# A change to a kernel

A Trainium2 kernel in raw Bass. Each change is traced through the code before it is run; then its result is given, and at the end why.

## The inputs

From the reference program:

~~~python
D_MODEL = 1024
BATCH = 1
SEQ = 256
DEPTH = 2
CHUNK = 64
PLE_DIM = 256
EPS = 1e-6
N_EVEN = (DEPTH + 1) // 2
N_ODD = DEPTH // 2
MIX_WIDTH = D_MODEL
A_HEADS = 8
A_HEAD_DIM = MIX_WIDTH // 2 // A_HEADS
A_WIDTH = A_HEADS * A_HEAD_DIM
GMLP_BLOCK = 128
B_WIDTH = MIX_WIDTH - A_WIDTH
CONV_W = 3
AB_IN = 2 * A_WIDTH + 3 * B_WIDTH
C_HEAD_DIM = 128
C_HEADS = D_MODEL // C_HEAD_DIM
C_WIDTH = C_HEADS * C_HEAD_DIM
D_FF = ((8 * D_MODEL // 3 + 127) // 128) * 128
N_EXPERTS = 8
TOP_K = 2
E_FF = 7 * D_MODEL // 2
kernel_name = "hybrid_gmlp_shortconv_hgrn2_moe_trunk"
_drawn_inputs = setup_inputs
def setup_inputs(seed: int = 0) -> dict:
    key = jax.random.key(seed)
    ks = iter(jax.random.split(key, 32))
    f32 = jnp.float32
    def nrm(shape, scale):
        return jax.random.normal(next(ks), shape, f32) * scale
    return {
        "x": nrm((BATCH, SEQ, D_MODEL), 1.0),
        "p": nrm((DEPTH, BATCH, SEQ, PLE_DIM), 1.0),
        "norm_g": 1.0 + nrm((DEPTH, 4, D_MODEL), 0.1),
        "w_in_ab": nrm((N_EVEN, D_MODEL, AB_IN), D_MODEL ** -0.5),
        "a_ln_g": 1.0 + nrm((N_EVEN, A_WIDTH), 0.1),
        "a_ln_b": nrm((N_EVEN, A_WIDTH), 0.1),
        "a_ws": nrm((N_EVEN, A_HEADS, GMLP_BLOCK, GMLP_BLOCK), GMLP_BLOCK ** -0.5),
        "a_bs": 1.0 + nrm((N_EVEN, A_HEADS, GMLP_BLOCK), 0.1),
        "b_conv": nrm((N_EVEN, CONV_W, B_WIDTH), CONV_W ** -0.5),
        "w_out_ab": nrm((N_EVEN, MIX_WIDTH, D_MODEL), MIX_WIDTH ** -0.5),
        "ffn_w_gu": nrm((N_EVEN, D_MODEL, 2 * D_FF), D_MODEL ** -0.5),
        "ffn_w_down": nrm((N_EVEN, D_FF, D_MODEL), D_FF ** -0.5),
        "w_in_c": nrm((N_ODD, D_MODEL, 4 * C_WIDTH), D_MODEL ** -0.5),
        "lb_param": nrm((DEPTH, C_WIDTH), 0.5),
        "c_onorm_g": 1.0 + nrm((N_ODD, C_WIDTH), 0.1),
        "w_out_c": nrm((N_ODD, C_WIDTH, D_MODEL), C_WIDTH ** -0.5),
        "w_router": nrm((N_ODD, D_MODEL, N_EXPERTS), D_MODEL ** -0.5),
        "b_router": nrm((N_ODD, N_EXPERTS), 0.01),
        "e_w_gu": nrm((N_ODD, N_EXPERTS, D_MODEL, 2 * E_FF), D_MODEL ** -0.5),
        "e_w_down": nrm((N_ODD, N_EXPERTS, E_FF, D_MODEL), E_FF ** -0.5),
        "ple_w_proj": nrm((DEPTH, PLE_DIM, D_MODEL), PLE_DIM ** -0.5),
        "ple_w_gate": nrm((DEPTH, D_MODEL, D_MODEL), D_MODEL ** -0.5),
    }
def setup_inputs(seed=0):
    import zlib
    import numpy as np
    out = dict(_drawn_inputs(seed))
    spreads = {}
    factors = {}
    for name, (base, spread) in spreads.items():
        noise = np.random.default_rng([zlib.crc32(name.encode()), seed]).standard_normal(out[name].shape)
        drawn = base * np.exp(spread * noise) if base else spread * noise
        out[name] = __import__('jax').numpy.asarray(drawn.astype(out[name].dtype))
    for name, factor in factors.items():
        out[name] = (out[name] * factor).astype(out[name].dtype)
    return out
~~~

## The kernel

This version passes the check below. Parts that the changes do not touch are left out, as marked.

~~~python
from contextlib import ExitStack
import concourse.bass as bass
from concourse import mybir
ALU = mybir.AluOpType
ACT = mybir.ActivationFunctionType
AXX = mybir.AxisListType.X
F32 = mybir.dt.float32
F32R = mybir.dt.float32r
BF16 = mybir.dt.bfloat16
I32 = mybir.dt.int32
U8 = mybir.dt.uint8
P = 128
RING = 6
# ... lines 14 to 16 left out
N = 512
EPS = 1e-6
V_N00, V_N02, V_N10, V_N12, V_LB0, V_LB1, V_ABS, V_CONV, V_ON, V_COLS = 0, 8, 16, 24, 32, 40, 48, 56, 68, 76
def trunk(nc, x_d, pT_d, columns_d, norm_g, w_in_ab, a_ln_g, a_ln_b, wsT_d, w_out_ab, ffn_w_gu,
          ffn_w_down, w_in_c, c_onorm_g, w_out_c, w_router, b_router, e_w_gu, e_w_down,
          ple_w_proj, ple_w_gate, out_d):
    _, SEQ, D = x_d.shape
    T = SEQ // P
    KT = D // P
    HK = KT // 2
    FF = ffn_w_down.shape[1]
    FB = FF // 256
# ... lines 29 to 37 left out
    HEADS, HD = 8, 128
# ... lines 39 to 41 left out
    G_OUT = G_AB + 2 * 5
    G_FFN = G_OUT + 4
    G_PLE0 = G_FFN + 3 * FB
# ... lines 45 to 47 left out
    assert G_MOE % RING == 0 and ITEM % RING == 0 and G_MOE % RAW == 0
    with ExitStack() as ctx:
        def sb(name, shape, dt=F32):
            return ctx.enter_context(nc.sbuf_tensor(name, shape, dt))
        def sem(name):
            return ctx.enter_context(nc.semaphore(name))
        raw = sb("raw", [P, RAW, GW])
        w_hi = sb("w_hi", [P, RING, GW], F32R)
        w_lo = sb("w_lo", [P, RING, GW], F32R)
# ... lines 57 to 61 left out
        hT_hi = sb("hT_hi", [P, N], F32R)
        hT_lo = sb("hT_lo", [P, N], F32R)
        he = sb("he", [P, MAIN])
        SC = sb("SC", [P, 9 * 1024 + 8])
        ident = sb("ident", [P, P])
        ident16 = sb("ident16", [P, P], BF16)
        ones = sb("ones", [P, P], BF16)
        before = sb("before", [P, P], BF16)
# ... lines 70 to 80 left out
        means = sb("means", [P, 8 * T])
        exponent = sb("exponent", [P, 1])
        rt = sb("rt", [P, 384])
        marks_cur = sb("marks_cur", [P, 4 + 2 * T])
        marks = marks_cur[:, 0:4]
        cur = marks_cur[:, 4:4 + 2 * T].rearrange("p (k t) -> p k t", k=2)
        PS = ctx.enter_context(nc.psum_tensor("PS", [P, 8, N], F32))
        def area(k, n=1):
            return SC[:, 1024 * k:1024 * (k + n)]
        av = area(0).rearrange("p (t n) -> p t n", t=T)
        xb = area(1).rearrange("p (t n) -> p t n", t=T)
        bg = area(2).rearrange("p (t n) -> p t n", t=T)
        wsT = area(4).rearrange("p (h i) -> p h i", h=AH)
        lng = SC[:, 5 * 1024:5 * 1024 + AW]
        lnb = SC[:, 5 * 1024 + AW:6 * 1024]
        vc = area(6).rearrange("p (t n) -> p t n", t=T)
        sq = area(7).rearrange("p (t n) -> p t n", t=T)
        cT = SC[:, 8 * 1024:8 * 1024 + HK * (SEQ + 2)].rearrange("p (k s) -> p k s", k=HK)
        conv = area(5).rearrange("p (k s) -> p k s", k=HK)
        ybT = area(7).rearrange("p (k s) -> p k s", k=HK)
        uu = xn[:, 0, :].rearrange("p (t n) -> p t n", t=T)
        ya = xn[:, 1, :].rearrange("p (t n) -> p t n", t=T)
        yg = (area(5).rearrange("p (c n) -> p c n", c=2), area(8).rearrange("p (c n) -> p c n", c=2))
        PAIRS = (FB - 3) // 2 - 1
        hT_views = tuple(v[:, :].rearrange("p (k c) -> p k c", c=P) for v in (hT_hi, hT_lo))
# ... lines 106 to 111 stand in the diff
        pT_in = SC[:, 4 * 1024 + 512:5 * 1024]
        embeds = (area(6, 2).rearrange("p (t c n) -> p t c n", t=T, c=2),
                  area(0, 2).rearrange("p (t c n) -> p t c n", t=T, c=2))
        yx = xn[:, :, :].rearrange("p t (c n) -> p t c n", c=2)
        qT = area(0, 2).rearrange("p (h s) -> p h s", h=HEADS)
        kT = area(2, 2).rearrange("p (h s) -> p h s", h=HEADS)
        attn = area(4, 2).rearrange("p (h t n) -> p h t n", h=HEADS, t=T)
        attx = area(6).rearrange("p (h n) -> p h n", h=HEADS)
        iv = area(7, 2).rearrange("p (t n) -> p t n", t=T)
        f_nat = area(4, 2).rearrange("p (t n) -> p t n", t=T)
        q_nat = area(7, 2).rearrange("p (t n) -> p t n", t=T)
        fT = xn[:, :, :].rearrange("p t n -> p (t n)").rearrange("p (h s) -> p h s", h=HEADS)
        tot = area(6)
        oo = area(0, 2).rearrange("p (t n) -> p t n", t=T)
        osq = (junk[:, :].bitcast(F32), area(3))
        gg = xn
        x_cols = area(0, 2).rearrange("p (t k c) -> p t k c", t=T, k=KT)
        acc = area(0, 2).rearrange("p (t n) -> p t n", t=T)
        yo = area(0)
        xg_rows = area(1)
        ROWS = 2 * SEQ
        ybuf = nc.dram_tensor("ybuf", [ROWS + P, D], F32).ap()
        xbuf = nc.dram_tensor("xbuf", [SEQ, D], F32).ap()
        spare = seg[:, :, :].rearrange("p k n -> p (k n)").bitcast(F32)
        row = spare[:, 0:T * (ITEMS + 2)].rearrange("p (t j) -> p t j", t=T)
# ... lines 137 to 147 left out
        moved_at = SC[:, 4 * 1024 + T * P + T * P // 2:4 * 1024 + 2 * T * P]
        sel = SC[:, 4 * 1024:4 * 1024 + T * P].rearrange("p (t c) -> p t c", t=T)
        sel16 = SC[:, 4 * 1024 + T * P:4 * 1024 + T * P + T * P // 2].bitcast(BF16).rearrange("p (t c) -> p t c", t=T)
        x_half = [sem(f"x_half{h}") for h in range(2)]
        x_full = sem("x_full1")
        raw_full = [(sem(f"raw_full{i}a"), sem(f"raw_full{i}b")) for i in range(RING)]
        hi_done, lo_done, used = sem("hi_done"), sem("lo_done"), sem("used")
        onorm_full = sem("onorm_full")
        gain_full, gain_free = sem("gain_full"), sem("gain_free")
        columns_full, router_full, ws_full, ln_full, p_full = (
            sem("columns_full"), sem("router_full"), sem("ws_full"), sem("ln_full"), sem("p_full"))
        consts, seg_in = sem("consts"), sem("seg_in")
        s_wsE = sem("wsT_ready")
        columns_by_dve, columns_by_act = sem("columns_by_dve"), sem("columns_by_act")
        wr_scaled, total_done = sem("wr_scaled"), sem("total_done")
        xT_psum, xT_act, xT_ready = sem("xT_psum"), sem("xT_act"), sem("xT_ready")
        xn_ready = sem("xn_ready")
        ss_ready, rstd_ready = sem("ss_ready"), sem("rstd_ready")
        mean_ready, y_rstd_ready = sem("mean_ready"), sem("y_rstd_ready")
        y_squared = sem("y_squared")
        x_ready, y_half = sem("x_ready"), sem("y_half")
        v_gelu, vn_ready, xb_ready, c_ready, bg_ready, u_ready = (
            sem("v_gelu"), sem("vn_ready"), sem("xb_ready"), sem("c_ready"), sem("bg_ready"), sem("u_ready"))
        cT_psum, cT_ready, bgT_psum, yb_ready, gm_done, ya_ready = (
            sem("cT_psum"), sem("cT_ready"), sem("bgT_psum"), sem("yb_ready"), sem("gm_done"), sem("ya_ready"))
        yT_psum, ybT_ready, yb_act, ya_act, yaT_ready = sem("yT_psum"), sem("ybT_ready"), sem("yb_act"), sem("ya_act"), sem("yaT_ready")
# ... lines 174 to 180 stand in the diff
            sem("fT_psum"), sem("fT_act"), sem("k_ready"), sem("qT_psum"), sem("qT_act"))
        qk_ready, at_done, attn_ready, gate_half = sem("qk_ready"), sem("at_done"), sem("attn_ready"), sem("gate_half")
        o_done, o_sq, o_ready = sem("o_done"), sem("o_sq"), sem("o_ready")
        met, fifth_done = sem("met"), sem("fifth_done")
        exp_ask, exp_done = sem("exp_ask"), sem("exp_done")
        lg_done, lg_max, lg_exp, sel_cnt, cnt_done, table_ready = (
            sem("lg_done"), sem("lg_max"), sem("lg_exp"), sem("sel_cnt"), sem("cnt_done"), sem("table_ready"))
        sel_ready, tsel_psum, selT_ready = sem("sel_ready"), sem("tsel_psum"), sem("selT_ready")
        gat_done, xg_act, xg_ready = sem("gathered"), sem("xg_act"), sem("xg_ready")
        ye_rest = sem("ye_rest")
        go_act, go_dve = sem("go_act"), sem("go_dve")
        ye_act, sc_done, acc_done = sem("ye_act"), sem("scattered"), sem("acc_done")
        x_stored, src_ready, x_rows, rows_held = sem("x_stored"), sem("src_ready"), sem("x_rows"), sem("rows_held")
        rows_zero, rows_psum, dst_ready, y_evac, rows_written, y_loaded, y_seen = (
            sem("rows_zero"), sem("rows_psum"), sem("dst_ready"), sem("y_evac"), sem("rows_written"), sem("y_loaded"),
            sem("y_seen"))
        rank_ready, acc_scaled = sem("rank_ready"), sem("acc_scaled")
        dve_step, pool_step = sem("dve_step"), sem("pool_step")
        stored = sem("stored")
        more_raw = [area(k, 2) for k in (2, 5, 7)]
        def raw_slot(g):
            return g % RAW if g < G_MOE else g % RING
        def raw_part(g, s):
            k = raw_slot(g)
            return raw[:, k, s * HW:(s + 1) * HW] if k < RAW else more_raw[k - RAW][:, s * HW:(s + 1) * HW]
        def raw_count(g, turns):
            if g < G_MOE:
                return turns * (16 * RING // RAW) + 16 * (g // RAW + 1)
            return turns * 16 + 16 * ((g - G_MOE) // RING + 1 + (G_MOE // RAW if g % RING < RAW else 0))
# ... lines 210 to 233 left out
        def _(sp):
            def load(g, src, turns=0, first=False):
                back = RAW if g < G_MOE or first else RING
                for s in range(2):
                    part = slice(s * HW, (s + 1) * HW)
                    if g >= RAW:
                        free = lo_done if g < G_MOE or first else used
                        sp.wait_ge(free, turns * 2 * RING + (2 * (g - back) + s + 1))
# ... lines 242 to 261 left out
            with sp.Fori(0, (FB - 1) // 2) as it:
                for j in range(2):
                    load_gu(G_FFN + 2 + 3 * j, 2 * it + j + 1, it)
                    load_down(G_FFN + 4 + 3 * j, 2 * it + j, it)
            load_down(G_PLE0 - 1, FB - 1)
# ... lines 267 to 283 left out
            def unit_gu(g, e, u, turns, first=False):
                for q in range(4):
                    if first and q == RAW:
                        sp.wait_ge(o_ready, T)
                    src = e_w_gu[bass.ds(e, 1), bass.ds(u * 4 + q, 1), :, :]
                    load(g + q, src.rearrange("e g p n -> p (e g n)"), turns, first and q < RAW)
            def unit_down(g, e, u, turns):
                for j in range(2):
                    for s in range(2):
                        src = dn[bass.ds(e, 1), bass.ds(u * (N * D) + (2 * j + s) * P * D, P * D)]
                        sp.wait_ge(used, turns * 2 * RING + (2 * (g + j - RING) + s + 1))
# ... lines 295 to 327 left out
        def _(pool):
# ... lines 329 to 333 left out
            step(pool.memset(ident[:, :], 0.0))
            step(pool.affine_select(out=ident[:, :], in_=ident[:, :], compare_op=ALU.not_equal, fill=1.0, base=0,
# ... lines 336 to 413 left out
            pool.wait_ge(used, last_item * (EU * 2 * RING) + (2 * (G_MOE + ITEM - 4)))
# ... lines 415 to 419 left out
        def _(pe):
# ... lines 421 to 426 left out
            def part(g, s, t, pair, h, first, last):
                for j in (2 * s, 2 * s + 1):
                    r = slice(j * N, (j + 1) * N)
                    tok = slice(t * P, (t + 1) * P)
                    m = split_matmul(PS[:, banks_of[pair][t], :], xT_hi[:, HK * h + j, tok], xT_lo[:, HK * h + j, tok],
                                     w_hi[:, g % RING, r], w_lo[:, g % RING, r],
                                     first and j == 0, last and j == HK - 1)
                return m
            def half_granule(g, pair, h, first, last, turns=0):
                for s in range(2):
                    pe.wait_ge(lo_done, turns * 2 * RING + (2 * g + s + 1))
                    for t in range(T):
                        m = part(g, s, t, pair, h, first, last)
                    m.then_inc(used, 1)
            def seg(g, pair, h, t, first, last, ready=None, closing=False, turns=0):
                if ready is not None:
                    pe.wait_ge(xT_ready, 2 * (ready + t) + h + 1)
                for s in range(2):
                    if t == 0:
                        pe.wait_ge(lo_done, turns * 2 * RING + (2 * g + s + 1))
                    m = part(g, s, t, pair, h, first, last)
                    if t == T - 1:
                        m.then_inc(used, 1)
# ... lines 450 to 452 left out
            def tile_by_tile(granules, ready, turn=(), closing=False, turns=0):
                for t in range(T):
                    for g, pair, h, first, last in granules:
                        if g == granules[-1][0] and t < len(turn):
                            turn[t]()
                        seg(g, pair, h, t, first, last, ready, closing and last, turns)
            def turn_half(src, t, b, final=False):
                for j in range(HK):
                    kt = HK * b + j
                    m = pe.transpose(PS[:, tile_bank(t, final) + b, j * P:(j + 1) * P], src[:, t, kt * P:(kt + 1) * P],
                                     ident[:, :])
# ... lines 464 to 490 left out
            for k in range(HK):
                for t in range(T):
                    c = (k % 2) * SEQ + t * P
                    m = pe.transpose(PS[:, 2 + k // 2, c:c + P], xb[:, t, k * P:(k + 1) * P], ident[:, :])
# ... lines 495 to 498 left out
            for k in range(HK):
                for t in range(T):
                    c = (k % 2) * SEQ + t * P
                    m = pe.transpose(PS[:, 4 + k // 2, c:c + P], bg[:, t, k * P:(k + 1) * P], ident[:, :])
            m.then_inc(bgT_psum, 1)
            half_granule(G_AB + 9, 0, 0, False, True)
            pe.wait_ge(s_wsE, 1)
            pe.wait_ge(vn_ready, 1)
            pe.wait_ge(cT_ready, 1)
            for h in range(AH):
                o = PS[:, 2 + h // 4, (h % 4) * P:(h % 4 + 1) * P].rearrange("p (t d) -> p t d", t=T)
                m = pe.matmul(o, wsT[:, h, :], vc[:, :, h * AD:(h + 1) * AD], start=True, stop=True,
                              skip_group_check=True)
            m.then_inc(gm_done, 1)
            pe.wait_ge(yb_ready, 1)
            seg(G_OUT, OUT, 1, 0, True, False)
            seg(G_OUT + 1, OUT + 1, 1, 0, True, False)
            pe.wait_ge(ya_ready, 1)
            for k in range(HK):
                for t in range(T):
                    c = (k % 2) * SEQ + t * P
                    m = pe.transpose(PS[:, k // 2, c:c + P], ya[:, t, k * P:(k + 1) * P], ident[:, :])
            m.then_inc(yT_psum, 1)
            seg(G_OUT, OUT, 1, 1, True, False)
            pe.wait_ge(yaT_ready, 1)
            seg(G_OUT + 2, OUT, 0, 0, False, True, closing=True)
            seg(G_OUT + 3, OUT + 1, 0, 0, False, True, closing=True)
            seg(G_OUT + 1, OUT + 1, 1, 1, True, False)
            seg(G_OUT + 2, OUT, 0, 1, False, True)
            turn_x(0, 0)
            seg(G_OUT + 3, OUT + 1, 0, 1, False, True)
# ... lines 530 to 543 stand in the diff
                                    w_hi[:, g % RING, w], w_lo[:, g % RING, w], start, stop)
            def down_half(g, r, turns=0, first=False):
                pe.wait_ge(lo_done, turns * 2 * RING + (2 * g + r + 1))
                for c in range(2):
                    for t in range(T):
                        m = down_part(g, r, c, t, first and r == 0, False)
                m.then_inc(used, 1)
            def ffn_down(g, n, turns=0, first=False):
                pe.wait_ge(hT_ready, n)
                for r in range(2):
                    down_half(g, r, turns, first)
            def ffn_last(g, n):
                pe.wait_ge(hT_ready, n)
                pe.wait_ge(lo_done, 2 * g + 2)
                for t in range(T):
                    for c in range(2):
                        for r in range(2):
                            m = down_part(g, r, c, t, False, r == 1, hT_last)
                            if t == T - 1 and c == 1:
                                m.then_inc(used, 1)
                        if not (t == T - 1 and c == 1):
                            m.then_inc(y_half, 1)
            def gu_seg(k, t):
                seg(G_FFN + k, k // 2, k % 2, t, k % 2 == 0, k % 2 == 1, T)
            for k in range(3):
                gu_seg(k, 0)
            turn_x(0, 1)
# ... lines 571 to 587 stand in the diff
            for j in range(2):
                ffn_block(j, PAIRS - 1)
            ffn_block(0, PAIRS)
# ... lines 591 to 597 stand in the diff
                pe.wait_ge(lo_done, turns * 2 * RING + (2 * g + kk + 1))
                for c in range(2):
                    for t in range(T):
                        a_hi, a_lo = (v[:, kk * T + t, :] for v in pT_split[layer])
                        w = slice(kk * D + c * N, kk * D + (c + 1) * N)
                        m = split_matmul(PS[:, embed_banks[layer][2 * c + t], :], a_hi, a_lo,
                                         w_hi[:, g % RING, w], w_lo[:, g % RING, w], kk == 0, kk == 1)
                if counts[kk]:
                    m.then_inc(used, counts[kk])
            def ple_gate(g, stage, xt, following, final, turns=0):
                pair = OUT_FINAL if final else OUT
                tile_by_tile([(g + j, pair + j // 2, j % 2, j % 2 == 0, j % 2 == 1) for j in range(4)],
                             xt, [lambda: turn_x(stage, 1, final)] + following, True, turns)
            pe.wait_ge(pT_ready, 1)
            proj_half(0, G_PLE0, 0)
            turn_x(1, 0)
            proj_half(0, G_PLE0, 1)
            ple_gate(G_PLE0 + 1, 1, 2 * T, [lambda: turn_x(2, 0)], False)
            def proj(n, evac=None):
                c, h = n // 2, n % 2
                if evac:
                    pe.wait_ge(*evac)
                half_granule(G_INC + n, c % 2, h, h == 0, h == 1)
            def proj_part(n, s):
                h = n % 2
# ... lines 623 to 625 left out
                m.then_inc(used, 1)
            def proj_quarter(n, s, t):
# ... lines 628 to 631 left out
                if t == T - 1:
                    m.then_inc(used, 1)
            def turn_heads(src, signal):
                for hd in range(HEADS):
                    for t in range(T):
                        c = (hd % 2) * SEQ + t * P
                        m = pe.transpose(PS[:, 4 + hd // 2, c:c + P], src[:, t, hd * P:(hd + 1) * P], ident[:, :])
# ... lines 639 to 776 left out
            def turn_xg(n):
                pe.wait_ge(x_rows, n * 16)
                for k in range(KT):
                    m = pe.transpose(PS[:, 6 + k // HK, (k % HK) * P:(k % HK) * P + CAP], xg_rows[0:CAP, k * P:(k + 1) * P],
                                     ident[0:CAP, 0:CAP])
# ... lines 782 to 799 left out
            def unit_gu(g, turns, sides=(0, 1), quarters=False):
                for side in sides:
                    for k in range(KT):
# ... lines 803 to 810 left out
                        if j % 2:
                            m.then_inc(used, 1)
            def unit_turn(n):
                pe.wait_ge(h_ready, n)
                for b in range(3):
                    for a in range(0, P, 32):
                        m = pe.matmul(PS[a:a + 32, 2, b * P:(b + 1) * P], hh[:, b * P + a:b * P + a + 32], ident[:, :],
                                      start=True, stop=True, skip_group_check=True)
                m.then_inc(hT_psum, 1)
# ... lines 820 to 826 left out
            def unit_down(g, n, turns, first=False):
                pe.wait_ge(hT_ready, n)
                for j in range(2):
                    for r in range(2):
                        landed(g + j, r, turns)
                        for c in range(2):
                            m = down_round(g, j, r, c, first and j == 0 and r == 0, True)
                        m.then_inc(used, 1)
            def last_down(g, n, turns):
                pe.wait_ge(hT_ready, n)
                for j, r, c in ((0, 0, 0), (0, 0, 1), (0, 1, 0), (0, 1, 1), (1, 0, 0), (1, 1, 0), (1, 0, 1), (1, 1, 1)):
# ... lines 838 to 840 left out
                    if c == 1:
                        m.then_inc(used, 1)
                    elif j == 1 and r == 1:
                        m.then_inc(y_half, 1)
            def item(i, last, first=False):
                if first:
                    pe.wait_ge(silu_done, FB + 1)
                    unit_gu(G_MOE + 4, 0, (0,))
                    unit_turn(FB + 1)
# ... lines 850 to 858 left out
                unit_down(G_MOE + 8, i * EU + (FB + 1), i * EU, True)
                unit_turn(i * EU + (FB + 2))
                if not last:
                    turn_xg(i + 1)
                with pe.Fori(1, EU - 1 if last else EU) as u:
# ... lines 864 to 866 left out
                    unit_down(G_MOE + 8, i * EU + u + (FB + 1), i * EU + u)
                    unit_turn(i * EU + u + (FB + 2))
                if last:
# ... lines 870 to 872 left out
                    last_down(G_MOE + ITEM - 2, i * EU + (FB + EU), i * EU)
# ... lines 874 to 906 left out
        def _(act):
            def hi(g, turns=0):
                for s in range(2):
                    part = slice(s * HW, (s + 1) * HW)
                    if g >= RING:
                        act.wait_ge(used, turns * 2 * RING + (2 * (g - RING) + s + 1))
                    act.wait_ge(raw_full[raw_slot(g)][s], raw_count(g, turns))
                    act.activation(w_hi[:, g % RING, part], raw_part(g, s), ACT.Copy).then_inc(hi_done, 1)
            def product(g, turns=0):
                act.wait_ge(used, turns * 2 * RING + 2 * g)
# ... lines 917 to 919 left out
            def xT_half(t, n, v, b, final=False):
                act.wait_ge(xT_psum, 2 * T * n + 2 * t + b + 1)
                if v is None:
                    act.activation(xT_hi[:, HK * b:HK * (b + 1), t * P:(t + 1) * P],
                                   PS[:, tile_bank(t, final) + b, :].rearrange("p (k c) -> p k c", k=HK),
                                   ACT.Copy).then_inc(xT_act, 1)
                    return
                for j in range(HK):
                    kt, src = HK * b + j, PS[:, tile_bank(t, final) + b, j * P:(j + 1) * P]
                    m = act.activation(xT_hi[:, kt, t * P:(t + 1) * P], src, ACT.Copy,
# ... lines 930 to 953 left out
            act.activation(sg[:, 0:1], ones[:, 0:1], ACT.Copy)
# ... lines 955 to 962 left out
            for k in range(KT):
                m = act.activation(wr[:, k, :], wr[:, k, :], ACT.Copy, scale=vcol[:, V_N12 + k:V_N12 + k + 1])
# ... lines 965 to 972 left out
            by_tile(xb, PS[:, 2:4, :], ACT.Copy, 0, xb_ready)
            his(9, 12)
            product(G_AB + 8)
            by_tile(bg, PS[:, 6:8, :], ACT.Copy, 0, bg_ready)
            act.wait_ge(cT_psum, 1)
            act.activation(cT[:, :, 2:SEQ + 2], PS[:, 2:4, :].rearrange("p b (k s) -> p (b k) s", k=2),
                           ACT.Copy).then_inc(cT_ready, 1)
            hi(12)
            product(G_AB + 9)
            act.wait_ge(ybT_ready, 1)
            act.activation(xT_hi[:, HK:KT, :], ybT, ACT.Copy).then_inc(yb_act, 1)
            product(G_AB + 10)
            by_tile(uu, PS[:, 0:2, :], ACT.Gelu_apprx_tanh, 0, u_ready)
            hi(13)
            act.wait_ge(yT_psum, 1)
            act.activation(xT_hi[:, 0:HK, :], PS[:, 0:2, :].rearrange("p b (k s) -> p (b k) s", k=2),
                           ACT.Copy).then_inc(ya_act, 1)
            his(14, 16)
            for c in range(2):
                act.wait_ge(y_half, Y_OUT + c + 1)
                square_psum(0, c)
            his(16, 18)
            xT(0, 1, V_N02)
            for c in range(2):
                product(G_OUT + 3 + c)
                square_psum(1, c)
            square_x(0)
            his(18, 20)
            xT(1, 1, V_N02)
            square_x(1)
            def silu(b):
                for t in range(T):
# ... lines 1005 to 1029 stand in the diff
                product(G_FFN + 10 + 3 * j, it)
                silu(3 + j)
                hi(29 + 3 * j, it)
# ... lines 1033 to 1044 stand in the diff
            def gate(t, c, final=False):
                act.activation(embeds[1 if final else 0][:, t, c, :], PS[:, tile_bank(t, final) + c, :], ACT.Sigmoid).then_inc(gate_act, 1)
            product(G_PLE0 - 2)
            pT(1)
            for c in range(2):
                act.wait_ge(y_half, Y_FFN + c + 1)
                square_psum(0, c)
            act.wait_ge(y_half, Y_FFN + 3)
            square_psum(1, 0)
            product(G_PLE0)
            square_psum(1, 1)
            xT(0, 2, None)
            his(51, 52)
            product(G_PLE0 + 1)
            xT(1, 2, None)
            his(52, 54)
            for t in range(T):
                if t:
                    his(54, 56)
                for c in range(2):
                    if t == 0:
                        act.wait_ge(y_half, Y_PLE0 + c + 1)
                    else:
                        product(G_PLE0 + 3 + 2 * c)
                    gate(t, c)
# ... lines 1070 to 1074 left out
            by_tile(f_nat[:, :, 0:N], PS[:, 0:2, :], ACT.Copy, 2, f_evac)
            his(59, 61)
            product(G_INC + 4)
            by_tile(f_nat[:, :, N:D], PS[:, 2:4, :], ACT.Copy, 2, f_evac)
            his(61, 62)
            product(G_INC + 6)
            by_tile(q_nat[:, :, 0:N], PS[:, 0:2, :], ACT.Copy, 2, q_evac)
# ... lines 1082 to 1087 left out
            by_tile(q_nat[:, :, N:D], PS[:, 2:4, :], ACT.Copy, 2, q_evac)
# ... lines 1089 to 1095 left out
            by_tile(iv[:, :, 0:N], PS[:, 0:2, :], ACT.Copy, 2, i_evac)
            hi(67)
            product(G_INC + 12)
            by_tile(iv[:, :, N:D], PS[:, 2:4, :], ACT.Copy, 2, i_evac)
            act.wait_ge(at_done, 6)
            act.wait_ge(met, 1)
            for a in range(0, P, 32):
                c = a // 2
                m = act.activation(attn[a:a + 16, :, :, a + 16:a + 32].rearrange("p h t n -> p (h t) n"),
                                   PS[a:a + 16, level_bank(5):level_bank(5) + 2, :].rearrange(
                                       "p b (g n) -> p (b g) n", n=P // 2)[:, :, c:c + 16], ACT.Copy)
# ... lines 1107 to 1109 left out
            for a in range(0, P, P // 2):
                c = a // 2
                act.activation(attn[a:a + 32, :, :, a + 32:a + 64].rearrange("p h t n -> p (h t) n"),
                               PS[a:a + 32, level_bank(6):level_bank(6) + 2, :].rearrange(
                                   "p b (g n) -> p (b g) n", n=P // 2)[:, :, c:c + 32], ACT.Copy)
            act.wait_ge(at_done, 8)
            act.activation(attn[0:P // 2, :, :, P // 2:P].rearrange("p h t n -> p (h t) n"),
                           PS[0:P // 2, level_bank(7):level_bank(7) + 2, :].rearrange("p b (g n) -> p (b g) n", n=P // 2),
                           ACT.Copy).then_inc(attn_ready, 1)
# ... lines 1119 to 1138 left out
            def x_columns(t):
                act.wait_ge(xT_psum, 2 * T * 5 + 2 * t + 2)
                act.activation(x_cols[:, t, HK:KT, :],
                               PS[:, tile_bank(t, False) + 1, :].rearrange("p (k c) -> p k c", k=HK), ACT.Copy).then_inc(columns_by_act, 1)
            def scale_x(t):
                act.wait_ge(rstd_ready, 3 * T + t + 1)
                act.activation(xn[:, t, :], x[:, t, :], ACT.Copy, scale=rstd(3, t)).then_inc(xn_ready, 1)
# ... lines 1146 to 1148 left out
            square_half(0, 0)
            square_half(0, 1)
            x_columns(0)
            for c in range(2):
                product(G_OUTC + 2 + 2 * c)
                square_psum(1, c)
            scale_x(0)
            square_half(1, 0)
            square_half(1, 1)
            x_columns(1)
            scale_x(1)
            for quarter in (0, 2):
                act.wait_ge(gat_done, quarter + 1)
                for k in (2 * quarter, 2 * quarter + 1):
                    m = act.activation(xe[:, k, :], PS[:, GATHERED[quarter], (k % 2) * P:(k % 2) * P + CAP], ACT.Copy,
                                       scale=vcol[:, V_N12 + k:V_N12 + k + 1])
                m.then_inc(xg_act, 1)
            act.wait_ge(lg_max, 1)
            act.activation(rt[:, 2 * E:4 * E], rt[:, 4 * E:6 * E], ACT.Exp).then_inc(lg_exp, 1)
            def xg(n):
                act.wait_ge(gat_done, n * 2 + 1)
                for k in range(HK):
                    m = act.activation(xe[:, k, :], PS[:, 6, k * P:k * P + CAP], ACT.Copy,
                                       scale=vcol[:, V_N12 + k:V_N12 + k + 1])
                m.then_inc(go_act, 1)
# ... lines 1174 to 1180 stand in the diff
                    part = slice(s * HW, (s + 1) * HW)
                    act.wait_ge(raw_full[j][s], raw_count(G_MOE + j, turns))
                    act.activation(w_hi[:, j, part], raw_part(G_MOE + j, s), ACT.Copy).then_inc(hi_done, 1)
            act.activation(wr[:, 0, 0:1], ones[:, 0:1], ACT.Silu)
            def output(g, turns):
                product(g, turns)
                halves = yo.rearrange("p (c n) -> p c n", c=2)
                act.activation(halves[0:CAP, :, 0:MAIN], PS[0:CAP, 4:6, 0:MAIN], ACT.Copy)
                for k in range(3):
                    m = act.activation(halves[32 * k:32 * (k + 1), :, MAIN:N], PS[CAP:P, 4:6, k * P:(k + 1) * P], ACT.Copy)
                m.then_inc(y_evac, 1)
            def item(i, last, first=False):
                product(G_MOE + 2, i * EU)
                unit_silu()
                if not first:
                    act.sem_inc(go_act, 1)
                    act.wait_ge(rows_written, i * 16)
                output(G_MOE + 4, i * EU)
                unit_hT(i * EU + (FB + 1))
                if last:
                    act.wait_ge(tsel_psum, 1)
                    act.activation(selT[0:CAP, :, :], PS[0:CAP, 3, 0:T * P].rearrange("p (t c) -> p t c", t=T),
                                   ACT.Copy).then_inc(selT_ready, 1)
                def unit(u, end):
                    product(G_MOE + 8, i * EU + u)
# ... lines 1206 to 1213 left out
                    unit_hT(i * EU + u + (FB + 2))
                with act.Fori(0, EU - 2) as u:
                    unit(u, False)
                if last:
                    act.wait_ge(rank_ready, 1)
                    act.wait_ge(y_loaded, 32)
                    for t in range(T):
                        act.activation(acc[:, t, :], acc[:, t, :], ACT.Copy, scale=by_rank[:, 0, t:t + 1]).then_inc(acc_scaled, 1)
# ... lines 1222 to 1232 left out
            for c in range(2):
# ... lines 1234 to 1237 left out
                act.activation(ye[0:CAP, c * N:c * N + MAIN], PS[0:CAP, 4 + c, 0:MAIN], ACT.Copy).then_inc(ye_act, 1)
# ... lines 1239 to 1257 left out
        def _(dve):
# ... lines 1259 to 1267 left out
            def lo_half(g, s, turns=0):
                part = slice(s * HW, (s + 1) * HW)
                dve.wait_ge(hi_done, turns * 2 * RING + (2 * g + s + 1))
                dve.tensor_tensor(w_lo[:, g % RING, part], raw_part(g, s), w_hi[:, g % RING, part].bitcast(F32),
                                  ALU.subtract).then_inc(lo_done, 1)
# ... lines 1273 to 1314 left out
            def xT_half(t, n, v, b, final=False):
                dve.wait_ge(xT_act, 2 * T * (5 if final else n) + 2 * t + b + 1)
                if v is None:
                    part = (slice(None), slice(HK * b, HK * (b + 1)), slice(t * P, (t + 1) * P))
                    dve.tensor_tensor(xT_lo[part], PS[:, tile_bank(t, final) + b, :].rearrange("p (k c) -> p k c", k=HK),
                                      xT_hi[part].bitcast(F32), ALU.subtract).then_inc(xT_ready, 1)
                    return
                for j in range(HK):
                    kt, src = HK * b + j, PS[:, tile_bank(t, final) + b, j * P:(j + 1) * P]
                    dst, up = xT_lo[:, kt, t * P:(t + 1) * P], xT_hi[:, kt, t * P:(t + 1) * P].bitcast(F32)
                    m = dve.scalar_tensor_tensor(out=dst, in0=src, scalar=vcol[:, v + kt:v + kt + 1],
                                                 in1=up, op0=ALU.mult, op1=ALU.subtract)
# ... lines 1327 to 1340 left out
            step(dve.tensor_tensor(lbc[:, 2, :], l0, lbc[:, 0, :], ALU.subtract))
            step(dve.tensor_tensor(lbc[:, 3, :], l1, lbc[:, 0, :], ALU.subtract))
# ... lines 1343 to 1358 left out
            emit(dve.tensor_copy(ident16[:, :], ident[:, :]))
# ... lines 1360 to 1365 left out
            step(dve.tensor_tensor(lbc[:, 0, :], lbc[:, 2, :], lbc[:, 0, :], ALU.subtract))
# ... lines 1367 to 1377 left out
            step(dve.tensor_tensor(ch, vh, m1.unsqueeze(2).broadcast_to([P, AG, AD]), ALU.subtract))
            lo(8)
            dve.wait_ge(xb_ready, 1)
            dve.wait_ge(used, 2 * (G_AB + 6))
# ... lines 1382 to 1411 left out
            dve.tensor_tensor(xT_lo[:, HK:KT, :], ybT, xT_hi[:, HK:KT, :].bitcast(F32), ALU.subtract).then_inc(yb_ready, 1)
# ... lines 1413 to 1419 left out
                m = dve.scalar_tensor_tensor(out=ya[:, :, cols], in0=src, scalar=vcol[:, V_ABS + h:V_ABS + h + 1],
                                             in1=uu[:, :, cols], op0=ALU.add, op1=ALU.mult)
            m.then_inc(ya_ready, 1)
            lo(12)
            lo_half(13, 0)
            dve.wait_ge(ya_act, 1)
            dve.tensor_tensor(xT_lo[:, 0:HK, :], PS[:, 0:2, :].rearrange("p b (k s) -> p (b k) s", k=2),
                              xT_hi[:, 0:HK, :].bitcast(F32), ALU.subtract).then_inc(yaT_ready, 1)
            lo_half(13, 1)
            los(14, 16)
            for c in range(2):
                dve.wait_ge(y_half, Y_OUT + c + 1)
                weigh_psum(0, c, 1)
            stats_y(0, 0)
            add_y(0, 0)
            lo(16)
            xT(0, 1, V_N02)
            for c in range(2):
                dve.wait_ge(used, 2 * (G_OUT + 3 + c))
                weigh_psum(1, c, 1)
            stats_y(0, 1)
            add_y(0, 1)
            lo(17)
            norm_x(1, 0)
            lo(18)
# ... lines 1445 to 1471 stand in the diff
                hidden(2 * it + (j + 4), 3 + j)
                lo(29 + 3 * j, it)
# ... lines 1474 to 1485 stand in the diff
                up, low = pT_split[n - 1]
                dve.tensor_tensor(low, pT_in.rearrange("p (k c) -> p k c", c=P), up.bitcast(F32),
                                  ALU.subtract).then_inc(pT_ready, 1)
            def embed_half(n, t, c):
                g, xc = embeds[n][:, t, c, :], x[:, t, c * N:(c + 1) * N]
                dve.wait_ge(gate_act, 2 * T * n + 2 * t + c + 1)
                step(dve.tensor_tensor(g, g, PS[:, embed_banks[n][2 * c + t], :], ALU.mult))
                dve.tensor_tensor(xc, xc, g, ALU.add).then_inc(x_ready, 1)
            def embed(n, t):
                for c in range(2):
                    embed_half(n, t, c)
            pT(1)
            for c in range(2):
                dve.wait_ge(y_half, Y_FFN + c + 1)
                weigh_psum(0, c, 2)
            stats_y(1, 0)
            add_y(1, 0)
            dve.wait_ge(y_half, Y_FFN + 3)
            weigh_psum(1, 0, 2)
            dve.wait_ge(used, 2 * G_PLE0)
            weigh_psum(1, 1, 2)
            xT(0, 2, None)
            stats_y(1, 1)
            add_y(1, 1)
# ... lines 1510 to 1547 left out
            def meet_diagonal():
                for a in range(0, P, 32):
                    square = ident[a:a + 32, a:a + 32].unsqueeze(1).broadcast_to([32, T * HEADS, 32])
# ... lines 1551 to 1560 left out
            for lv in range(1, 8):
                width, blocks = 2 ** (lv - 1), HEADS * SEQ // 2 ** (lv - 1)
# ... lines 1563 to 1566 left out
                shape = [P, blocks // 2, width]
# ... lines 1568 to 1608 left out
            ranks = SC[:, 4 * 1024 + T * P:4 * 1024 + T * P + 2 * T * E * E].rearrange(
# ... lines 1610 to 1629 left out
            for c in range(2):
                dve.wait_ge(used, 2 * (G_OUTC + 2 + 2 * c))
# ... lines 1632 to 1655 left out
            step(dve.tensor_tensor(lm.rearrange(tE, t=T), lg.rearrange(tE, t=T), mx.unsqueeze(2).broadcast_to([P, T, E]),
                                   ALU.subtract))
# ... lines 1658 to 1706 left out
            def unit_hidden(n):
                dve.wait_ge(silu_done, n)
                dve.tensor_tensor(hh[:, 0:MAIN], sg[:, 0:MAIN], PS[:, 1, 0:MAIN], ALU.mult).then_inc(h_ready, 1)
            def lo_tail(j):
                for s in range(2):
                    part = slice(s * HW, (s + 1) * HW)
                    dve.wait_ge(hi_done, 2 * (G_MOE + j) + s + 1)
                    dve.tensor_tensor(w_lo[:, j, part], raw_part(G_MOE + j, s), w_hi[:, j, part].bitcast(F32),
                                      ALU.subtract).then_inc(lo_done, 1)
            def tables():
# ... lines 1717 to 1757 left out
                step(dve.tensor_tensor(tab[0][:, :, E + 1:E + 1 + XTRA], tab[0][:, :, E + 1:E + 1 + XTRA], passed,
                                       ALU.subtract))
                dve.tensor_copy(itab[0:1, 0:2 + XTRA], head[0:1, :]).then_inc(table_ready, 1)
            def rank_gates(last_item):
# ... lines 1762 to 1766 left out
                step(dve.tensor_tensor(part_gate, gates, part_gate, ALU.subtract))
# ... lines 1768 to 1782 left out
            def item(i, last):
# ... lines 1784 to 1786 left out
                def unit(u, end):
                    unit_hidden(i * EU + u + (FB + 2))
# ... lines 1789 to 1806 left out
                if not last:
                    unit_hidden(i * EU + EU + (FB + 1))
                    dve.sem_inc(go_dve, 1)
            dve.wait_ge(used, 2 * (G_MOE + 4))
            unit_hidden(FB + 1)
# ... lines 1812 to 1824 left out
            for c in range(2):
                if c == 0:
                    dve.wait_ge(y_half, Y_MOE + 1)
                else:
                    dve.wait_ge(used, ended * 2 * RING + 2 * G_MOE)
# ... lines 1830 to 1897 left out
~~~

## The check

Each version is built for the chip and then run in the instruction-level simulator with its race detector on. The run must end, and the outputs must be finite and agree with the reference within bounds. A version can fail by a data race, a semaphore race, a deadlock, NaN or inf, wrong values, a read of memory that it has not written, or a refusal by the build. The simulator fills memory that was never written with NaN and refuses most reads of bytes that still belong to an earlier tile. The race detector takes semaphore waits and drains, with what follows from them, as order. Queue order serves between TensorE's matmuls and transposes, except in the row-tile case below; on another engine it does not order a compute instruction's write after an earlier compute instruction's read, whatever the distance. It also counts as data races, when nothing orders them, two engines on one PSUM bank and 32-partition quadrant, reads included; two matmuls from different row tiles of one tiling mode into one bank and quadrant; and two Pool instructions in which different Q7 cores both read or both write the same 16 partitions, the cores being counted from each operand's start partition. A wait on an engine's compute instruction covers its earlier compute instructions. Most reads of SBUF or PSUM bytes last written under another tensor's name are refused, padding included.

## Change 1, to the kernel above

~~~diff
--- before.py
+++ after.py
@@ -106,6 +106,7 @@
         hT_last = (xT_hi[:, 0:HK, P:2 * P], xT_lo[:, 0:HK, P:2 * P])
         pT_split = ((xT_hi[:, HK:KT, P:2 * P], xT_lo[:, HK:KT, P:2 * P]),
                     (xT_hi[:, HK:KT, 0:P], xT_lo[:, HK:KT, 0:P]))
+        h_turned = SC[:, 3 * 1024:3 * 1024 + N]
         sg = junk[:, :].bitcast(F32)[:, 0:N]
         hh = junk[:, :].bitcast(F32)[:, N:2 * N]
         selT = junk[:, :].bitcast(F32).rearrange("p (t n) -> p t n", t=T)[:, :, MAIN:N]
@@ -174,7 +175,7 @@
         silu_done, h_ready, cur_step = sem("silu_done"), sem("h_ready"), sem("cur_step")
         hT_psum, hT_act, hT_ready = sem("hT_psum"), sem("hT_act"), sem("hT_ready")
         pT_act, pT_ready = sem("pT_act"), sem("pT_ready")
-        gate_act = sem("gate_act")
+        gate_act, turned = sem("gate_act"), sem("h_turned")
         f_evac, q_evac, i_evac, g_evac = (
             sem("f_evac"), sem("q_evac"), sem("i_evac"), sem("g_evac"))
         fT_psum, fT_act, k_ready, qT_psum, qT_act = (
@@ -530,14 +531,6 @@
             def ffn_gu(g, b, turns=0):
                 half_granule(g, b % 2, 0, True, False, turns)
                 half_granule(g + 1, b % 2, 1, False, True, turns)
-            def ffn_turn(n, b):
-                pe.wait_ge(h_ready, n)
-                hv = hh.rearrange("p (t q r) -> p t r q", t=T, r=2)
-                for r in range(2):
-                    for t in range(T):
-                        c = (r * T + t) * P
-                        m = pe.transpose(PS[:, 2 * (b % 2), c:c + P], hv[:, t, r, :], ident[:, :])
-                m.then_inc(hT_psum, 1)
             def down_part(g, r, c, t, start, stop, turned=hT_views):
                 w = slice(r * D + c * N, r * D + (c + 1) * N)
                 return split_matmul(PS[:, 4 + 2 * t + c, :], turned[0][:, r * T + t, :], turned[1][:, r * T + t, :],
@@ -571,17 +564,13 @@
             gu_seg(3, 0)
             for k in range(3):
                 gu_seg(k, 1)
-            ffn_turn(1, 0)
             gu_seg(3, 1)
             ffn_down(G_FFN + 4, 1, 0, True)
-            ffn_turn(2, 1)
             ffn_gu(G_FFN + 5, 2)
             ffn_down(G_FFN + 7, 2)
-            ffn_turn(3, 2)
             def ffn_block(j, it):
                 ffn_gu(G_FFN + 8 + 3 * j, 3 + j, it)
                 ffn_down(G_FFN + 10 + 3 * j, 2 * it + (j + 3), it)
-                ffn_turn(2 * it + (j + 4), 3 + j)
             with pe.Fori(0, PAIRS - 1) as it:
                 for j in range(2):
                     ffn_block(j, it)
@@ -591,7 +580,6 @@
             ffn_gu(G_FFN + 11, 4, PAIRS)
             pe.wait_ge(hT_ready, FB - 1)
             down_half(G_FFN + 13, 0, PAIRS)
-            ffn_turn(FB, 4)
             down_half(G_FFN + 13, 1, PAIRS)
             ffn_last(G_PLE0 - 1, FB)
             def proj_half(layer, g, kk, turns=0, counts=(1, 1)):
@@ -1005,25 +993,27 @@
                     m = act.activation(sg[:, t * 256:(t + 1) * 256], PS[:, 2 * (b % 2) + t, 0:256], ACT.Silu,
                                        scale=rstd(1, t))
                 m.then_inc(silu_done, 1)
-            def hT(n, b):
-                act.wait_ge(hT_psum, n)
-                act.activation(hT_hi[:, :], PS[:, b, :], ACT.Copy).then_inc(hT_act, 1)
+            def hT(n, it=0):
+                act.wait_ge(turned, 2 * it + n)
+                if n > 1:
+                    act.wait_ge(used, it * (2 * RING) + 2 * (G_FFN + 3 * n - 1))
+                act.activation(hT_hi[:, :], h_turned, ACT.Copy).then_inc(hT_act, 1)
             product(G_FFN + 2)
             act.wait_ge(rstd_ready, 2 * T)
             silu(0)
             hi(20)
-            hT(1, 0)
+            hT(1)
             hi(21)
             product(G_FFN + 4)
             silu(1)
             hi(22)
-            hT(2, 2)
+            hT(2)
             hi(23)
             his(24, 26)
             product(G_FFN + 7)
             silu(2)
             hi(26)
-            hT(3, 0)
+            hT(3)
             def ffn_block(j, it):
                 hi(27 + 3 * j, it)
                 hi(28 + 3 * j, it)
@@ -1033,12 +1023,12 @@
             with act.Fori(0, PAIRS) as it:
                 for j in range(2):
                     ffn_block(j, it)
-                    hT(2 * it + (j + 4), 2 * ((3 + j) % 2))
+                    hT(j + 4, it)
             ffn_block(0, PAIRS)
-            hT(FB - 1, 2)
+            hT(4, PAIRS)
             ffn_block(1, PAIRS)
-            act.wait_ge(hT_psum, FB)
-            act.activation(hT_last[0], PS[:, 0, :].rearrange("p (k c) -> p k c", k=HK), ACT.Copy).then_inc(hT_act, 1)
+            act.wait_ge(turned, FB)
+            act.activation(hT_last[0], h_turned.rearrange("p (k c) -> p k c", k=HK), ACT.Copy).then_inc(hT_act, 1)
             def pT(n):
                 act.wait_ge(p_full, 16 * n)
                 act.activation(pT_split[n - 1][0], pT_in.rearrange("p (k c) -> p k c", c=P), ACT.Copy).then_inc(pT_act, 1)
@@ -1174,7 +1164,7 @@
             def unit_silu():
                 act.activation(sg[:, 0:MAIN], PS[:, 0, 0:MAIN], ACT.Silu).then_inc(silu_done, 1)
             def unit_hT(n):
-                act.wait_ge(hT_psum, n)
+                act.wait_ge(hT_psum, n - FB)
                 act.activation(he[:, :], PS[:, 2, 0:MAIN], ACT.Copy).then_inc(hT_ready, 1)
             def hi_tail(j, turns):
                 for s in range(2):
@@ -1445,27 +1435,38 @@
             xT(1, 1, V_N02)
             norm_x(1, 1)
             lo(19)
-            def hidden(n, b):
+            def turn_hidden(n):
+                dve.wait_ge(h_ready, n)
+                blocks = h_turned.rearrange("p (r t c) -> p r t c", r=2, t=T)
+                for of in range(0, P, 32):
+                    for to in range(0, P, 32):
+                        m = dve.transpose(blocks[to:to + 32, :, :, of:of + 32],
+                                          hh.rearrange("p (t q r) -> p r t q", t=T, r=2)[of:of + 32, :, :, to:to + 32])
+                m.then_inc(turned, 1)
+            def hidden(n, b, first=False):
                 dve.wait_ge(silu_done, n)
+                if not first:
+                    dve.wait_ge(turned, n - 1)
                 for t in range(T):
                     cols = slice(t * 256, (t + 1) * 256)
                     m = dve.scalar_tensor_tensor(out=hh[:, cols], in0=PS[:, 2 * (b % 2) + t, 256:512], scalar=rstd(1, t),
                                                  in1=sg[:, cols], op0=ALU.mult, op1=ALU.mult)
                 m.then_inc(h_ready, 1)
-            def hT(n, b):
+                turn_hidden(n)
+            def hT(n):
                 dve.wait_ge(hT_act, n)
-                dve.tensor_tensor(hT_lo[:, :], PS[:, b, :], hT_hi[:, :].bitcast(F32), ALU.subtract).then_inc(hT_ready, 1)
-            hidden(1, 0)
+                dve.tensor_tensor(hT_lo[:, :], h_turned, hT_hi[:, :].bitcast(F32), ALU.subtract).then_inc(hT_ready, 1)
+            hidden(1, 0, True)
             lo(20)
-            hT(1, 0)
+            hT(1)
             lo(21)
             hidden(2, 1)
             lo(22)
-            hT(2, 2)
+            hT(2)
             los(23, 26)
             hidden(3, 2)
             lo(26)
-            hT(3, 0)
+            hT(3)
             def ffn_block(j, it):
                 lo(27 + 3 * j, it)
                 lo(28 + 3 * j, it)
@@ -1474,12 +1475,12 @@
             with dve.Fori(0, PAIRS) as it:
                 for j in range(2):
                     ffn_block(j, it)
-                    hT(2 * it + (j + 4), 2 * ((3 + j) % 2))
+                    hT(2 * it + (j + 4))
             ffn_block(0, PAIRS)
-            hT(FB - 1, 2)
+            hT(FB - 1)
             ffn_block(1, PAIRS)
             dve.wait_ge(hT_act, FB)
-            dve.tensor_tensor(hT_last[1], PS[:, 0, :].rearrange("p (k c) -> p k c", k=HK), hT_last[0].bitcast(F32),
+            dve.tensor_tensor(hT_last[1], h_turned.rearrange("p (k c) -> p k c", k=HK), hT_last[0].bitcast(F32),
                               ALU.subtract).then_inc(hT_ready, 1)
             def pT(n):
                 dve.wait_ge(pT_act, n)
~~~

### Trace

1. The hunks, in the diff's order.
- a. New view `h_turned = SC[:, 3072:3584]`, 512 fp32, the first half of `area(3)`.
- b. New semaphore `turned`.
- c. PE `ffn_turn` is removed, with its `h_ready` wait, four transposes into bank 0 or 2, and its `hT_psum` increment.
- d, e. The calls `ffn_turn(1..3)`, the one in `ffn_block` and `ffn_turn(FB, 4)` are removed.
- f. ACT `hT(n, it)` waits on `turned` and `used`, and copies `h_turned` to `hT_hi`.
- g. ACT loop calls are renumbered; `hT_last[0]` comes from `h_turned`.
- h. ACT `unit_hT` waits `hT_psum >= n - FB`.
- i. DVE `turn_hidden` issues 16 transposes `hh` to `h_turned`; `hidden` waits `turned >= n - 1`; `hT_lo` comes from `h_turned`.
- j. DVE loop calls change; `hT_last[1]` comes from `h_turned`.

2. Constants. D_FF = 2816, FB = 11, PAIRS = 3, T = 2, RING = 6. G_PLE0 = G_FFN + 33. The PE calls `proj(n)` on `G_INC + n`, and ACT's `his(51, 52)` follows the last FFN block. With `hi(29 + 3j, it)` at j = 1, it = 3 the granule is 32 + 18 = 50. With G_FFN = 14, G_PLE0 is 47, which disagrees with `lo(20)` serving the first down granule `G_FFN + 4`. With G_FFN = 16, that granule is 20, G_PLE0 = 49, and granule 50 is G_PLE0 + 1. The rest uses offsets from G_FFN.

3. Is the transpose mapping right? The old code put `hv[:, t, r, :]` transposed at column (r·T + t)·128. The new output is `blocks[to:to+32, r, t, of:of+32]` and the input is `[of:of+32, r, t, to:to+32]`, both shaped [32, 2, 2, 32]. The Trainium skill, "VectorE: DVE Perf Modes", gives the DVE transpose as 32×32 blocks from SBUF to SBUF. Block (of, to) lands at (to, of), so the 16 calls build four full 128×128 transposes in the old column order. The input has stride 2 in its last dim and, where `of` and `to` differ, starts in another quadrant than the output. On whether that form is legal the Trainium skill does not say, so a refusal stays open.

4. Are the `turned` counts met? DVE runs `hidden` for n = 1, 2, 3, then 2·it + j + 4 = 4..9, then 10 and 11, with one increment each, 11 in all. ACT waits 1, 2, 3, then 2·it + (j + 4) = 4..9, then `hT(4, 3)` = 10, then FB = 11. Each wait names its own block.

5. Is `hh` ordered on DVE? `turn_hidden(n)` waits `h_ready >= n`, the increment on the last write of `hh`. The next `hidden` waits `turned >= n - 1` before it rewrites `hh`. Both directions are closed by those two lines.

6. Is `h_turned` rewritten under ACT's read? DVE `hT(n)` waits `hT_act >= n` and precedes `hidden(n+1)` on the queue, so ACT's copy of block n is complete. For block 11, `hT(FB - 1)` waits `hT_act >= 10` before `ffn_block(1, PAIRS)`.

7. Is `h_turned` rewritten under DVE's own read? `hT(n)` reads `h_turned` in its subtract and increments `hT_ready`. Queue order does not put a later write after that read. The waits before `turn_hidden(n+1)` are `hi_done`, `silu_done >= n+1`, `turned >= n` and `h_ready >= n+1`. The `h_ready` wait is on a DVE instruction issued after the subtract, and a wait on an engine's compute instruction covers its earlier compute instructions. `dve.wait_ge(h_ready, n)` closes it.

8. Is `hT_hi` rewritten under PE's read of block n−1? `product(g)` waits `used >= 2g`, all granules below g. Down block m is granule G_FFN + 3m + 1, so down n−1 is G_FFN + 3n − 2 and is complete at `used` = 2(G_FFN + 3n − 1). That matches the new wait: n = 2 gives 2(G_FFN + 5), after `ffn_down(G_FFN + 4)`; n = 4, it = 0 gives 2(G_FFN + 11), after `G_FFN + 10`; `hT(4, 3)` gives 36 + 2(G_FFN + 11), after down block 9. PE's order gu(0), gu(1), down 4, gu 5, 6, down 7 increments in granule order. No cycle arises, since `hi` for that down granule precedes `hT` on ACT. `hT_lo` follows through `hT_act`.

9. Which orders went with `ffn_turn`? Its wait `pe.wait_ge(h_ready, n)` told PE that DVE had read banks of block n. Gate-up b = n + 1 reuses the banks of block n. `ffn_gu(G_FFN + 5, 2)` follows `ffn_down(G_FFN + 4, 1)`, which waits `hT_ready >= 1`, after `hidden(1)`. In the loop, gu b = 3 + j follows the down that waited `hT_ready >= 2`, and overwrites banks of block 2 at j = 0. Each gate-up is covered by the preceding `hT_ready` wait, up to `ffn_gu(G_FFN + 11, 4, PAIRS)`, after `hT_ready >= 9`, on the banks of block 9.

10. Is `sg` rewritten under DVE's read? `silu(b)` writes `sg`, `hidden(n)` reads it. ACT's `hT(n)` waits `turned >= n` before the next `silu`, and that increment follows `hidden(n)` on DVE. This holds for n = 1..10.

11. `hT_last` is `xT_hi[:, 0:HK, 128:256]`, read by the last gate-up, granules G_FFN + 29 and 30. ACT's `product(G_FFN + 13, 3)` waits 36 + 2(G_FFN + 13) = 2(G_FFN + 31), which covers both. `xT_lo` follows through `hT_act >= 11`.

12. Do later phases reuse banks 0 to 3 safely? `proj_half` writes `embed_banks` after `ffn_last` waited `hT_ready >= 11`, which follows `hidden(11)`. The FFN's reads of these banks are done by then.

13. Who else uses `area(3)`? In layer 0 the printed views are areas 0, 1, 2, 4 to 8; `pT_in` starts at 4608, `embeds[0]` is areas 6 and 7. `kT`, `osq[1]` and `more_raw[0]` come later, behind PE's wait on `hT_ready >= 11` and what follows from it. The tensor name is `SC` throughout, and all 128 × 512 elements are written before the first read.

14. MoE counts. `hT_psum` now gains only from `unit_turn`, starting at 0. `unit_hT(i·EU + FB + 1)` waits i·EU + 1; the first is 1. `h_ready`, `hT_act`, `hT_ready` and `silu_done` still reach 11 after the FFN, so `unit_turn(FB + 1)` and `pe.wait_ge(silu_done, FB + 1)` are unchanged. Any other wait on `hT_psum` would sit in the left-out MoE lines. `unit_hidden` writes `hh` many DVE-completion waits after `turn_hidden(11)`.

15. Weighing. No printed line shows an unordered access, an unmet wait or a wrong index. The riskiest new access is the rewrite of `h_turned` after DVE's own subtract, closed by `dve.wait_ge(h_ready, n)`; next is ACT's rewrite of `hT_hi`, closed by the new `used` wait. The open risk is a refusal of the strided, cross-quadrant fp32 DVE transpose, or a different block treatment of its four-dim operands. The version is expected to pass.

Verdict before the run: it passes the check (chance of passing: 62 in 100).

### Result

The version passed the check. It also gave the right result on a Trainium2 chip.

## Why change 1 passed

A near version deadlocked:

~~~text
DeadlockException: Deadlock detected!
simulate(): machine quiescent with 7 timeline(s) still parked — deadlock:
  Core 0: ACT waits for PE, PE waits for ACT.
  The program has branches, so an instruction said to be still to come may never run.
  Core 0: ACT is stuck at I-6142 (Activation, kernel.py:1168): hT_psum (Sem164) is 1 and must be >= 12. PE I-4193 (Matmult, kernel.py:805) would add 1, but comes 60 instructions after I-4129, where PE is stuck; 5 more instructions would add to it.
[cut]
~~~

From that version to this one:

~~~diff
--- before.py
+++ after.py
@@ -1165,5 +1165,5 @@
                 act.activation(sg[:, 0:MAIN], PS[:, 0, 0:MAIN], ACT.Silu).then_inc(silu_done, 1)
             def unit_hT(n):
-                act.wait_ge(hT_psum, n)
+                act.wait_ge(hT_psum, n - FB)
                 act.activation(he[:, :], PS[:, 2, 0:MAIN], ACT.Copy).then_inc(hT_ready, 1)
             def hi_tail(j, turns):
@@ -1444,7 +1444,7 @@
                                           hh.rearrange("p (t q r) -> p r t q", t=T, r=2)[of:of + 32, :, :, to:to + 32])
                 m.then_inc(turned, 1)
-            def hidden(n, b):
+            def hidden(n, b, first=False):
                 dve.wait_ge(silu_done, n)
-                if not (isinstance(n, int) and n == 1):
+                if not first:
                     dve.wait_ge(turned, n - 1)
                 for t in range(T):
@@ -1457,5 +1457,5 @@
                 dve.wait_ge(hT_act, n)
                 dve.tensor_tensor(hT_lo[:, :], h_turned, hT_hi[:, :].bitcast(F32), ALU.subtract).then_inc(hT_ready, 1)
-            hidden(1, 0)
+            hidden(1, 0, True)
             lo(20)
             hT(1)
~~~

The weakest place lies outside the FFN block that the change rewrites. `ffn_turn` incremented `hT_psum` once per block, FB = 11 times, and the MoE waits were numbered on top of that: the first call is `unit_hT(i * EU + (FB + 1))`, n = 12. With `ffn_turn` gone, the printed code increments `hT_psum` only in `unit_turn`, so it stands at 1 after `unit_turn(FB + 1)`. The line `act.wait_ge(hT_psum, n - FB)` asks for 12 − 11 = 1. `h_ready`, `hT_act` and `hT_ready` keep their 11 FFN increments and need no shift.

The rule comes from the code: a wait value must be one that the semaphore reaches at the increment it waits for, counted over the increments that remain. The near version kept `act.wait_ge(hT_psum, n)`, and its message shows the result: ACT stuck at I-6142, "hT_psum (Sem164) is 1 and must be >= 12". The next increment, I-4193, lies behind I-4129, likely the `pe.wait_ge(hT_ready, n)` of `unit_down`, which that ACT copy must release.

The new buffer is ordered by `turned`, by `dve.wait_ge(h_ready, n)` and by `hT_act`. The `used` wait in ACT's `hT` replaces the order that PE's queue gave between a down product and the next rewrite of `hT_hi`; no run without it is shown.

The trace in hindsight. Step 14 decided it: first wait 1 against one increment of `unit_turn`. Steps 7 to 9 closed the race risks; their counts hold. Step 2 guessed: `G_AB` is left out, and "`lo(20)` serving the first down granule" is unsupported. G_FFN is likely 14, not 16: adding 33 + 5 + 16 + 4 granules (FFN, first PLE, `w_in_c`, `w_out_c`; the defining lines of the last three are left out) to 14 gives G_MOE = 72, which meets `G_MOE % RING == 0`, while 74 does not. Later steps use offsets and are unaffected. Steps 13 and 14 also rested on left-out lines (writers of `area(3)`, other `hT_psum` waits). The build accepted the strided DVE transpose doubted in steps 3 and 15, and the chip run gave right values with it.

To carry over. When a change removes a block that increments a semaphore, find every later wait on that semaphore, also in later phases, and recount its value from the increments that remain. List too the orders that the removed block gave through its engine's queue.
